# A change to a kernel

A Trainium2 kernel in raw Bass. Each change is traced through the code before it is run; then its result is given, and at the end why.

## The inputs

From the reference program:

~~~python
D_MODEL = 1024
BATCH = 1
SEQ = 1024
DEPTH = 2
GRID_W = 64
CTX_LEN = 256
HEAD_DIM = 64
ROPE_THETA = 10000.0
NORM_EPS = 1e-6
Q_BLOCK = 128
A_HEADS = 4
A_KV_HEADS = 2
B_HEADS = 4
B_QK_DIM = 32
B_V_DIM = 2 * B_QK_DIM
C_HEADS = 8
C_HEAD = 64
C_WIDTH = C_HEADS * C_HEAD
C_DECAY_LORA = 64
C_ICL_LORA = 64
C_GATE_LORA = 128
N_DIR = 2
C_GN_EPS = 64e-5
A_Q = A_HEADS * HEAD_DIM
A_KV = A_KV_HEADS * HEAD_DIM
B_Q = B_HEADS * 2 * B_QK_DIM
B_V = B_HEADS * B_V_DIM
C_SLICE = 3 * C_WIDTH + N_DIR * C_DECAY_LORA + N_DIR * C_ICL_LORA + C_GATE_LORA
IN_SPLITS = (A_Q, A_Q + A_KV, A_Q + 2 * A_KV, A_Q + 2 * A_KV + B_Q, A_Q + 2 * A_KV + 2 * B_Q, A_Q + 2 * A_KV + 2 * B_Q + B_V)
IN_WIDTH = A_Q + 2 * A_KV + 2 * B_Q + B_V + C_SLICE
MIX_WIDTH = A_HEADS * HEAD_DIM + B_HEADS * B_V_DIM + C_WIDTH
N_GROUPS = 4
EXPERTS_PER_GROUP = 8
N_EXPERTS = N_GROUPS * EXPERTS_PER_GROUP
TOP_K = 2
EXPERT_FF = 512
EXPERT_BLOCK = 128
~~~

The reference program's inputs, by name, type and shape:

~~~text
x: float32 [1, 1024, 1024]
c: float32 [1, 1024]
ctx: float32 [1, 256, 1024]
c_ctx: float32 [1024]
w_mod: float32 [2, 1024, 6144]
b_mod: float32 [2, 6144]
g_mix: float32 [2, 1024]
g_ffn: float32 [2, 1024]
w_in: float32 [2, 1024, 3200]
a_q_gain: float32 [2, 64]
a_k_gain: float32 [2, 64]
b_lq1: float32 [2, 32]
b_lk1: float32 [2, 32]
b_lq2: float32 [2, 32]
b_lk2: float32 [2, 32]
b_subln: float32 [2, 64]
c_mu: float32 [2, 1920]
c_w0: float32 [2, 2, 512]
c_w2: float32 [2, 2, 64, 512]
c_a0: float32 [2, 2, 512]
c_a2: float32 [2, 2, 64, 512]
c_g2: float32 [2, 128, 512]
c_k_k: float32 [2, 512]
c_k_a: float32 [2, 512]
c_r_k: float32 [2, 8, 64]
c_ln_w: float32 [2, 512]
c_ln_b: float32 [2, 512]
w_out: float32 [2, 1024, 1024]
r_w_group: float32 [2, 1024, 4]
r_b_group: float32 [2, 4]
r_w_expert: float32 [2, 1024, 32]
r_b_expert: float32 [2, 32]
e_w1: float32 [2, 32, 1024, 512]
e_w3: float32 [2, 32, 1024, 512]
e_w2: float32 [2, 32, 512, 1024]
g_final: float32 [1024]
~~~

## The kernel

This version passes the check below. Parts that the changes do not touch are left out, as marked.

~~~python
from contextlib import ExitStack, contextmanager
import numpy as np
import concourse.bass as bass
from concourse import mybir
F32 = mybir.dt.float32
I32 = mybir.dt.int32
U32 = mybir.dt.uint32
ALU = mybir.AluOpType
ACT = mybir.ActivationFunctionType
AX = mybir.AxisListType
ds = bass.ds
P = 128
D = 1024
DT = D // P
DEPTH = 2
SEQ = 1024
CTX = 256
TOK = SEQ + CTX
NT = TOK // P
CT = CTX // P
LT = SEQ // P
GRID_W = 64
EPS = 1e-6
HD = 64
A_Q, A_KV, B_Q, B_V = 256, 128, 256, 256
ATT = A_Q + 2 * A_KV + 2 * B_Q + B_V
CW = 512
CH = 8
# ... lines 29 to 32 left out
NG, EPG, NE, FF = 4, 8, 32, 512
# ... lines 34 to 36 left out
C = 64
NC_CTX = CTX // C
NC_LAT = SEQ // C
NZ = 2
ST = NZ * CH
PAD_ROWS = TOK + 3
SEGMENTS = {"ctx": (0, CT, 1), "lat": (CTX, LT, CTX + 2)}
def tokens_of(seg):
    return SEGMENTS[seg]
@contextmanager
def phase(nc):
    sems = []
    with ExitStack() as ctx:
        def sb(name, shape, dt=F32):
            return ctx.enter_context(nc.sbuf_tensor(nc_name(name), shape, dt))
        def sem(name):
            s = nc.alloc_semaphore(nc_name(name))
            sems.append(s)
            return s
# ... lines 56 to 62 left out
def rows(ap, start, n=P):
    return ap[ds(start, n), :]
# ... lines 65 to 76 left out
    cb, sb = table(32)
# ... lines 78 to 81 left out
    before = [i[:, None] < i[None, :], i[:, None] > i[None, :]]
# ... lines 83 to 109 left out
        self.gb = nc.dram_tensor("s_gb", [TOK, 2 * CW], F32).ap()
        self.yd = nc.dram_tensor("s_yd", [NZ, TOK, CW], F32).ap()
# ... lines 112 to 119 left out
        cond = sb("cond", [P, 2, DT])
# ... lines 121 to 132 left out
            def _(sp):
                sp.dma_start(cond[:, 0, :], ins["c"].rearrange("o (p t) -> p (o t)", t=DT)).then_inc(cond_in, 16)
                sp.dma_start(cond[:, 1, :], ins["c_ctx"].rearrange("(p t) -> p t", t=DT)).then_inc(cond_in, 16)
                sp.sem_inc(w_used, 2)
                for layer in range(DEPTH):
                    w = ins["w_mod"][layer].rearrange("(p t) n -> p t n", t=DT)
                    with sp.Fori(0, NCH // 2) as i:
                        for b in range(2):
                            n = (i * 2 + b)
                            sp.wait_ge(w_used, n + (1 + layer * NCH))
                            sp.dma_start(wt[b][:], w[:, :, ds(n * NW, NW)]).then_inc(w_in[b], 16)
                            src = ins["b_mod"][layer][ds(n * NW, NW)].partition_broadcast(2)
                            sp.dma_start(bias[b][:], src).then_inc(w_in[b], 16)
            @block.gpsimd
            def _(pool):
                pool.memset(zrow[:], 0.0).then_inc(zeroed, 1)
# ... lines 149 to 166 left out
            def _(dve):
                dve.wait_ge(sig_done, 1)
                dve.tensor_tensor(act[:].rearrange("p t j -> p j t"), cond[:], sig[:], ALU.mult).then_inc(act_done, 1)
                dve.sem_inc(stored, 32)
                for layer in range(DEPTH):
                    with dve.Fori(0, NCH // 2) as i:
                        for b in range(2):
                            n = (i * 2 + b)
                            dve.wait_ge(sums, n + (1 + layer * NCH))
                            dve.wait_ge(stored, (n + (1 + layer * NCH)) * 16)
                            dve.tensor_tensor(res[b][:], ps[0:2, b, :], bias[b][:], ALU.add).then_inc(added, 1)
            @block.tensor
            def _(pe):
                pe.wait_ge(act_done, 1)
                for layer in range(DEPTH):
                    with pe.Fori(0, NCH // 2) as i:
                        for b in range(2):
                            n = (i * 2 + b)
                            pe.wait_ge(w_in[b], (i + 1 + layer * NCH // 2) * 32)
                            if b == 0 and layer == 0:
                                pass
                            for t in range(DT):
                                mm = pe.matmul(ps[0:2, b, :], act[:, t, :], wt[b][:, t, :],
                                               start=(t == 0), stop=(t == DT - 1))
                            mm.then_inc(sums, 1)
                            pe.wait_ge(added, n + (1 + layer * NCH))
                            pe.sem_inc(w_used, 1)
NCK = [(n, min(512, IN_W - n)) for n in range(0, IN_W, 512)]
FIRST = {"ctx": 0, "lat": CT}
def input_projection_phase(nc, net, ps, layer):
    ins = net.ins
    with phase(nc) as (sb, sem):
        w = sb("w", [P, DT, IN_W])
        ident = sb("ident", [P, P])
        gain = sb("gain", [P, D])
        G = sb("G", [P, 2, D])
        S = sb("S", [P, 2, D])
# ... lines 204 to 206 left out
        small = sb("small", [P, 4])
        minus_half = sb("minus_half", [P, 1])
# ... lines 209 to 212 left out
        w_in, c_in, x_in, x_used = sem("w_in"), sem("c_in"), sem("x_in"), sem("x_used")
        mean_done, root_done, h_done = sem("mean_done"), sem("root_done"), sem("h_done")
        hT_ps, hT_done, prod, out_done, stored = (sem(n) for n in ("hT_ps", "hT_done", "prod", "out_done", "stored"))
        with nc.Block() as block:
            @block.sync
            def _(sp):
                sp.dma_start(ident[:], ins["k_ident"]).then_inc(c_in, 16)
                sp.dma_start(gain[:], ins["g_mix"][layer].partition_broadcast(P)).then_inc(c_in, 16)
                for j in range(2):
                    m = net.mod[layer][j]
                    sp.dma_start(S[:, j, :], m[0:D].partition_broadcast(P)).then_inc(c_in, 16)
                    sp.dma_start(G[:, j, :], m[D:2 * D].partition_broadcast(P)).then_inc(c_in, 16)
                sp.sem_inc(x_used, 1)
                for seg in ("ctx", "lat"):
                    r0, n, _ = tokens_of(seg)
                    with sp.Fori(0, n) as i:
                        sp.wait_ge(x_used, i + (1 + FIRST[seg]))
                        sp.dma_start(x[:], rows(net.x, i * P + r0)).then_inc(x_in, 16)
            @block.gpsimd
            def _(pool):
                pool.memset(minus_half[:], -0.5).then_inc(const_set, 1)
                pool.memset(zero[:], 0.0).then_inc(const_set, 1)
                pool.wait_ge(const_set, 2)
                if layer == 0:
                    pool.dma_start(net.ye[NE * P:].rearrange("(b p) n -> p b n", p=P),
                                   zero[:].unsqueeze(1).broadcast_to([P, OVER, D])).then_inc(ye_clear, 16)
                    pool.wait_ge(ye_clear, 16)
                for seg in ("ctx", "lat"):
                    with pool.Fori(0, tokens_of(seg)[1]) as i:
                        pool.wait_ge(mean_done, i + (1 + FIRST[seg]))
                        pool.tensor_tensor(small[:, 3:4], small[:, 1:2], minus_half[:], ALU.pow).then_inc(root_done, 1)
# ... lines 244 to 323 left out
def attention_phase(nc, net, ps, layer):
# ... lines 325 to 327 left out
    tiles_before = {"ctx": 0, "lat": CT if layer < DEPTH - 1 else 0}
    n_tiles = tiles_before["lat"] + LT
    chunks_before = {"ctx": 0, "lat": tiles_before["lat"] * HEADS}
    with phase(nc) as (sb, sem):
        ident = sb("ident", [P, P])
# ... lines 333 to 344 left out
        small = sb("small", [P, 4, 6])
# ... lines 346 to 358 left out
        c_in, v_in, lam_ready, lam_exp = sem("c_in"), sem("v_in"), sem("lam_ready"), sem("lam_exp")
        qk_in, qk_used, mean_done, root_done, qkr_done, qkr_ps, qkt_done = (
            sem(n) for n in ("qk_in", "qk_used", "mean_done", "root_done", "qkr_done", "qkr_ps", "qkt_done"))
        qs_clear, pool_step = sem("qs_clear"), sem("pool_step")
        qs_done, scores, max_done, exp_done, comb_done = (
            sem(n) for n in ("qs_done", "scores", "max_done", "exp_done", "comb_done"))
        chunk_ps, pT_done, pv_done, o_used = sem("chunk_ps"), sem("pT_done"), sem("pv_done"), sem("o_used")
        y_mean, y_root, y_done, stored = sem("y_mean"), sem("y_root"), sem("y_done"), sem("stored")
# ... lines 367 to 370 left out
        with nc.Block() as block:
# ... lines 372 to 589 left out
            def _(pe):
                pe.wait_ge(c_in, 16 * 15)
                pe.sem_inc(qkt_done, 2)
                for seg in ("ctx", "lat"):
                    with pe.Fori(0, tokens_of(seg)[1]) as i:
# ... lines 595 to 597 left out
                        for t in range(QB):
                            tr = pe.transpose(ps[:, t // 4, (t % 4) * P:(t % 4 + 1) * P],
# ... lines 600 to 608 left out
                for seg, kt in parts:
# ... lines 610 to 612 left out
                    with pe.Fori(0, tokens_of(seg)[1]) as i:
                        k = i + (1 + tiles_before[seg])
                        def turn_chunk(h, c):
# ... lines 616 to 618 left out
                            for t in range(n):
                                tr = pe.transpose(ps[:, 6, t * P:(t + 1) * P],
# ... lines 621 to 661 left out
def heads_of(ap, n=CH):
    return ap.rearrange("p (h d) -> p h d", d=HD)
def rwkv_input_phase(nc, net, ps, layer):
    ins = net.ins
    with phase(nc) as (sb, sem):
        ident = sb("ident", [P, P])
# ... lines 668 to 680 left out
        gb = sb("gb", [P, 2, CW])
        st = sb("st", [P, 5, CH])
        c_in, t_in, t_used, pf_done, lt_ps, lt_done = (sem(n) for n in
                                                       ("c_in", "t_in", "t_used", "pf_done", "lt_ps", "lt_done"))
        proj, pre_done, sig_done, ss_done, root_done, outs_done, stored = (
# ... lines 686 to 689 left out
        with nc.Block() as block:
# ... lines 691 to 711 left out
            def _(pool):
                pool.wait_ge(c_in, 160)
                for seg in ("ctx", "lat"):
                    with pool.Fori(0, tokens_of(seg)[1]) as i:
                        k = i + (1 + FIRST[seg])
                        pool.wait_ge(pf_done, k)
                        pool.tensor_tensor(kka[:], K, ka_g[:], ALU.mult).then_inc(pool_done, 1)
                        pool.tensor_tensor(rr[:], R, rk_g[:], ALU.mult).then_inc(pool_done, 1)
                        pool.wait_ge(kd_done, k)
                        pool.tensor_tensor(kd_sum[:], k_out[:, 0, :], k_out[:, 1, :], ALU.add).then_inc(pool_done, 1)
                        pool.wait_ge(pool_done, k * 4 - 1)
                        pool.tensor_tensor(rks[:], rr[:], kd_sum[:], ALU.mult).then_inc(pool_done, 1)
            @block.scalar
            def _(act):
                act.sem_inc(stored, 16 * 7)
                for seg in ("ctx", "lat"):
                    r0, n, _ = tokens_of(seg)
# ... lines 729 to 808 left out
            def _(pe):
                pe.wait_ge(c_in, 160)
                for seg in ("ctx", "lat"):
                    with pe.Fori(0, tokens_of(seg)[1]) as i:
                        k = i + (1 + FIRST[seg])
                        pe.wait_ge(pf_done, k)
                        for t in range(3):
                            tr = pe.transpose(ps[:, 0, t * P:(t + 1) * P],
# ... lines 817 to 825 left out
def scan_phase(nc, net, ps, layer):
    ins = net.ins
    PAIR = 2
    GR = PAIR * NZ
    TOP = LEVELS - 1
    with phase(nc) as (sb, sem):
        ident = sb("ident", [P, P])
# ... lines 833 to 843 left out
        G = sb("G", [P, PAIR, ST, P])
        at = sb("at", [P, 2, GR, CH, C])
        T, TT, YI = (sb(n, [P, GR, CH, C]) for n in ("T", "TT", "YI"))
        X = sb("X", [P, NZ, CH, C])
# ... lines 848 to 850 left out
        pe_step, pool_step = sem("pe_step"), sem("pool_step")
        in_sem = [sem("in_sem%d" % j) for j in range(PAIR)]
        stored = [sem("stored%d" % j) for j in range(PAIR)]
        c_in, ones_set, in_used, cums, ends, exps, end_exp, v_done, scaled = (
            sem(n) for n in ("c_in", "ones_set", "in_used", "cums", "ends", "exps", "end_exp", "v_done", "scaled"))
        turned, rac_done, kbc_done, g_ps, g_done, at_done, tt0_done = (
            sem(n) for n in ("turned", "rac_done", "kbc_done", "g_ps", "g_done", "at_done", "tt0_done"))
        t0_done, y_ps, yi_done, t_ps, t_done, tt_done, tt_ps, top_done = (
            sem(n) for n in ("t0_done", "y_ps", "yi_done", "t_ps", "t_done", "tt_done", "tt_ps", "top_done"))
        x_ps, x_done, u_ps, u_done, out_ps, out_done, s_ps, s_done = (
            sem(n) for n in ("x_ps", "x_done", "u_ps", "u_done", "out_ps", "out_done", "s_ps", "s_done"))
        segs = [("ctx", NC_CTX, 0, 0), ("lat", NC_LAT, CTX, NC_CTX)]
# ... lines 863 to 868 left out
        with nc.Block() as block:
# ... lines 870 to 887 left out
            def _(pool):
# ... lines 889 to 891 left out
                for seg, n, r0, before in segs:
                    with pool.Fori(0, n // PAIR) as i:
# ... lines 894 to 900 left out
                        for l in range(LEVELS):
                            for g in range(GR):
# ... lines 903 to 906 left out
                                elif l > 2:
                                    pool.wait_ge(y_ps, (k - 1) * (TOP * GR) + ((l - 3) * GR + g + 1))
# ... lines 909 to 912 left out
            def _(act):
                for j in range(PAIR):
                    act.sem_inc(stored[j], 32)
                for seg, n, r0, before in segs:
                    with act.Fori(0, n // PAIR) as i:
# ... lines 918 to 932 left out
                        for l in range(1, TOP):
                            for g in range(GR):
                                act.wait_ge(t_ps, (k - 1) * ((TOP - 1) * GR) + ((l - 1) * GR + g + 1))
                                act.activation(T[hi, g], bank(4 + g, hi), ACT.Copy).then_inc(t_done, 1)
                        for g in range(GR):
                            act.wait_ge(tt_ps, (k - 1) * GR + (g + 1))
                            act.activation(TT[hi, g], bank(4 + g, hi), ACT.Copy).then_inc(top_done, 1)
                        for j in range(PAIR):
                            for z in range(NZ):
                                act.wait_ge(x_ps, (k - 1) * 4 + (2 * j + z + 1))
                                act.activation(X[hi, z], bank(z, hi), ACT.Copy).then_inc(x_done, 1)
                            for z in range(NZ):
                                act.wait_ge(u_ps, (k - 1) * 4 + (2 * j + z + 1))
                                act.activation(vu[hi, j, zs(z), :], bank(2 + z, hi), ACT.Copy).then_inc(u_done, 1)
                            act.wait_ge(out_ps, k * PAIR + (j + 1))
                            act.wait_ge(stored[j], k * 32)
                            act.activation(yo[:, j].rearrange("p (z h) c -> p z (h c)", z=NZ), ps[0:C, 6:8, :],
                                           ACT.Copy).then_inc(out_done, 1)
# ... lines 951 to 958 left out
            def _(dve):
# ... lines 960 to 962 left out
                for seg, n, r0, before in segs:
                    with dve.Fori(0, n // PAIR) as i:
# ... lines 965 to 991 left out
                        for l in range(1, LEVELS):
                            for g in range(GR):
                                dve.wait_ge(y_ps, (k - 1) * (TOP * GR) + ((l - 1) * GR + g + 1))
# ... lines 995 to 1007 left out
            def _(pe):
# ... lines 1009 to 1011 left out
                for seg, n, r0, before in segs:
                    with pe.Fori(0, n // PAIR) as i:
# ... lines 1014 to 1030 left out
                        for j in range(PAIR):
                            for half, src in enumerate((rat, kbt)):
# ... lines 1033 to 1040 left out
                                for s in range(ST):
                                    tr = pe.transpose(ps[0:C, 4 * half + s // 4, (s % 4) * P:(s % 4 + 1) * P],
                                                      stc(src, j, s), ident[:])
                                tr.then_inc(turned, 1)
# ... lines 1045 to 1052 left out
                        for l in range(1, LEVELS):
                            for g in range(GR):
# ... lines 1055 to 1064 left out
                                mm.then_inc(y_ps, 1)
# ... lines 1066 to 1077 left out
                        for j in range(PAIR):
# ... lines 1079 to 1090 left out
                            for z in range(NZ):
                                pe.wait_ge(x_done, (k - 1) * 4 + (2 * j + z + 1))
                                pe.wait_ge(top_done, (k - 1) * GR + (NZ * j + z + 1))
                                pe.sem_inc(pe_step, 1)
                                for h in range(CH):
                                    mm = pe.matmul(bank(2 + z, hi)[:, h, :], TT[hi, NZ * j + z, h, :], X[hi, z, h, :],
                                                   start=True, stop=True)
                                mm.then_inc(u_ps, 1)
                            for z in range(NZ):
# ... lines 1100 to 1102 left out
                                for h in range(CH):
                                    s = CH * z + h
                                    mm = pe.matmul(bank(4 + z, slice(0, C))[:, h, :], stc(kbt, j, s), vu[:, j, s, :],
                                                   start=True, stop=True)
                                mm.then_inc(s_ps, 1)
                            pe.wait_ge(out_done, (k - 1) * PAIR + (j + 1))
                            pe.sem_inc(pe_step, 1)
                            for s in range(ST):
                                y = bank(6 + s // CH, slice(0, C))[:, s % CH, :]
                                pe.matmul(y, rac[:, j, s, 0:C], state[:, j, s // CH, s % CH, :], start=True, stop=False)
                                mm = pe.matmul(y, G[:, j, s, 0:C], vu[:, j, s, :], start=False, stop=True)
                            mm.then_inc(out_ps, 1)
# ... lines 1115 to 1122 stand in the diff
        ident = sb("ident", [P, P])
        w = sb("w", [P, DT, D])
        wr = sb("wr", [P, DT, RW])
        br = sb("br", [P, RW])
        rev = sb("rev", [P, RW])
        lnw, lnb = sb("lnw", [P, CW]), sb("lnb", [P, CW])
        gain = sb("gain", [P, D])
        GA, G, S = sb("GA", [P, 2, D]), sb("G", [P, 2, D]), sb("S", [P, 2, D])
        y = sb("y", [P, D])
        y2 = sb("y2", [P, CW])
        gb = sb("gb", [P, 2, CW])
# ... lines 1134 to 1153 stand in the diff
                bc = lambda ap: ap.partition_broadcast(P)
                sp.dma_start(ident[:], ins["k_ident"]).then_inc(c_in, 16)
                sp.dma_start(w[:], ins["w_out"][layer].rearrange("(t p) n -> p t n", p=P)).then_inc(c_in, 16)
                sp.dma_start(wr[:, :, 0:NG], ins["r_w_group"][layer].rearrange("(t p) n -> p t n", p=P)
                             ).then_inc(c_in, 16)
                sp.dma_start(wr[:, :, NG:], ins["r_w_expert"][layer].rearrange("(t p) n -> p t n", p=P)
                             ).then_inc(c_in, 16)
                sp.dma_start(br[:, 0:NG], bc(ins["r_b_group"][layer])).then_inc(c_in, 16)
                sp.dma_start(br[:, NG:], bc(ins["r_b_expert"][layer])).then_inc(c_in, 16)
                sp.dma_start(rev[:], bc(ins["k_rev"])).then_inc(c_in, 16)
                sp.dma_start(lnw[:], bc(ins["c_ln_w"][layer])).then_inc(c_in, 16)
                sp.dma_start(lnb[:], bc(ins["c_ln_b"][layer])).then_inc(c_in, 16)
                sp.dma_start(gain[:], bc(ins["g_ffn"][layer])).then_inc(c_in, 16)
                for j in range(2):
                    m = net.mod[layer][j]
# ... lines 1169 to 1211 stand in the diff
            def _(dve):
                dve.wait_ge(c_in, 16 * NCON)
# ... lines 1214 to 1228 stand in the diff
                        dve.drain()
                        dve.tensor_scalar(st[:, 1, :], st[:, 0, :], -1.0 / HD, None, ALU.mult)
                        dve.drain()
                        dve.tensor_tensor(heads_of(yc), heads_of(yc), b8(1), ALU.add)
                        dve.drain()
                        dve.tensor_tensor(ysq[:], yc, yc, ALU.mult)
                        dve.drain()
                        dve.tensor_reduce(st[:, 0, :], heads_of(ysq[:]), AX.X, ALU.add)
# ... lines 1237 to 1281 stand in the diff
                        def first_largest(v, r, top, out, at):
                            w_ = v.shape[-1]
                            dve.tensor_reduce(r1[:, top:top + 1], v, AX.X, ALU.max)
                            dve.drain()
                            c_ = sel[:, at, 0:w_]
                            dve.scalar_tensor_tensor(c_, v, r1[:, top:top + 1], r, ALU.is_equal, ALU.mult)
                            dve.drain()
                            dve.tensor_reduce(r1[:, top + 1:top + 2], c_, AX.X, ALU.max)
                            dve.drain()
                            dve.tensor_scalar(out, c_, r1[:, top + 1:top + 2], None, ALU.is_equal)
                            dve.drain()
                        pick = sel[:, 1, 0:NG]
                        first_largest(gl, rev[:, 0:NG], 0, pick, 0)
                        dve.tensor_scalar(ex[:, 0, 0:NG], gl, r1[:, 0:1], None, ALU.subtract)
                        dve.tensor_scalar(sel[:, 2, 0:NG], pick, 1.0, BIG, ALU.subtract, ALU.mult)
                        dve.drain()
                        dve.tensor_tensor(el3, el3, sel[:, 2, 0:NG].unsqueeze(2).broadcast_to([P, NG, EPG]), ALU.add)
# ... lines 1299 to 1350 stand in the diff
    n = NT - t0
    with phase(nc) as (sb, sem):
        ident, before, ones = sb("ident", [P, P]), sb("before", [P, P]), sb("ones", [P, P])
        before_e = sb("before_e", [NE, NE])
        e_row = sb("e_row", [P, NE])
        j_row = sb("j_row", [1, OVER])
        both = sb("both", [P, NT, NE])
        rank, place, w = sb("rank", [P, NT, NE]), sb("place", [P, NT, NE]), sb("w", [P, NT, NE])
        count, nov, shift = sb("count", [P, NE]), sb("nov", [P, NE]), sb("shift", [P, NE])
# ... lines 1360 to 1363 left out
        rowf = sb("rowf", [P, NT, 2])
        token = sb("token", [P, NT], I32)
        zero = sb("zero", [P, NB], I32)
        c_in, both_done, rank_ps, nov_done, novT_ps, novT_done, ov_ps, rows_done, cleared, scattered, pool_c = (
            sem(s) for s in ("c_in", "both_done", "rank_ps", "nov_done", "novT_ps", "novT_done", "ov_ps",
                             "rows_done", "cleared", "scattered", "pool_c"))
        with nc.Block() as block:
            @block.sync
            def _(sp):
                sp.dma_start(ident[:], ins["k_ident"]).then_inc(c_in, 16)
                sp.dma_start(before[:], ins["k_before"]).then_inc(c_in, 16)
                sp.dma_start(before_e[:], ins["k_before_e"]).then_inc(c_in, 16)
                sp.dma_start(e_row[:], ins["k_e_row"].partition_broadcast(P)).then_inc(c_in, 16)
                sp.dma_start(j_row[:], ins["k_j_row"].partition_broadcast(1)).then_inc(c_in, 16)
                sp.wait_ge(pool_c, 3)
                sp.dma_start(net.table.rearrange("(p b) o -> p (b o)", p=P), zero[:]).then_inc(cleared, 16)
            @block.gpsimd
            def _(pool):
                pool.memset(ones[:], 1.0).then_inc(pool_c, 1)
                pool.memset(zero[:], 0).then_inc(pool_c, 1)
                pool.iota(token[:], pattern=[[P, NT]], base=0, channel_multiplier=1).then_inc(pool_c, 1)
                pool.wait_ge(pool_c, 3)
                pool.wait_ge(cleared, 16)
                pool.wait_ge(rows_done, 1)
                for t in range(t0, NT):
                    for j in range(2):
                        pool.indirect_dma_start(net.table, bass.IndirectOffsetOnAxis(net.row[:, t, j:j + 1], 0),
                                                token[:, t:t + 1], None).then_inc(scattered, 16)
                pool.wait_ge(scattered, 16 * 2 * n)
# ... lines 1393 to 1440 left out
            def _(pe):
# ... lines 1442 to 1453 left out
                pe.transpose(ps[0:NE, 2, 0:P], nov[:], ident[:]).then_inc(novT_ps, 1)
                pe.wait_ge(novT_done, 1)
                pe.matmul(ps[:, 3, 0:NE], novT[:], before_e[:], start=True, stop=True).then_inc(ov_ps, 1)
def expert_phase(nc, net, ps, layer):
    ins = net.ins
    HF = FF // P
    with phase(nc) as (sb, sem):
        ident = sb("ident", [P, P])
# ... lines 1462 to 1465 left out
        xg = [sb(f"xg{b}", [P, D]) for b in range(2)]
# ... lines 1467 to 1471 left out
        c_in, pool_step, act_step = sem("c_in"), sem("pool_step"), sem("act_step")
# ... lines 1473 to 1475 left out
        x_in = [sem(f"x_in{b}") for b in range(2)]
        stored = [sem(f"stored{b}") for b in range(2)]
        x_ps, xT_done, up, sig, h_done, h_ps, hT_done, down, y_done = (
            sem(n) for n in ("x_ps", "xT_done", "up", "sig", "h_done", "h_ps", "hT_done", "down", "y_done"))
        UP = lambda b: 2 + 2 * b
        XB = lambda b: 6 * b
# ... lines 1482 to 1488 left out
        with nc.Block() as block:
            @block.sync
            def _(sp):
                sp.dma_start(ident[:], ins["k_ident"]).then_inc(c_in, 16)
# ... lines 1493 to 1511 left out
            def _(pool):
                pool.sem_inc(x_ps, 2)
                def pair(i, before):
                    m = i + (1 + before // 2)
                    for b in range(2):
                        q = i * 2 + (b + before + 1)
                        pool.wait_ge(x_ps, q)
                        pool.sem_inc(pool_step, 1)
# ... lines 1520 to 1522 left out
                        pool.sem_inc(pool_step, 1)
                        pool.indirect_dma_start(xg[b][:], None, net.f, bass.IndirectOffsetOnAxis(idx[b][:, 0:1], 0)
                                                ).then_inc(x_in[b], 16)
                pairs(pool, pair)
            @block.scalar
            def _(act):
                for b in range(2):
                    act.sem_inc(stored[b], 16)
                def pair(i, before):
                    m = i + (1 + before // 2)
                    for b in range(2):
                        q = i * 2 + (b + before + 1)
                        act.wait_ge(x_ps, q + 2)
                        act.activation(xT[b][:, 4:8, :], ps[:, XB(b) + 1, :].rearrange("p (t n) -> p t n", n=P),
                                       ACT.Copy).then_inc(xT_done, 1)
# ... lines 1538 to 1545 left out
                    for b in range(2):
# ... lines 1547 to 1549 left out
                        act.activation(yo[b][:], ps[:, UP(b):UP(b) + 2, :], ACT.Copy).then_inc(y_done, 1)
                        act.wait_ge(y_done, q + 2)
                        act.dma_start(rows(net.ye, (i * 2 + (b + before)) * P), yo[b][:]).then_inc(stored[b], 16)
# ... lines 1553 to 1560 left out
            def _(dve):
                def pair(i, before):
                    for b in range(2):
                        dve.wait_ge(x_ps, i * 2 + (b + before + 3))
                        dve.tensor_copy(xT[b][:, 0:4, :], ps[:, XB(b), :].rearrange("p (t n) -> p t n", n=P)
                                        ).then_inc(xT_done, 1)
                    for b in range(2):
                        dve.wait_ge(sig, i * 2 + (b + before + 1))
                        dve.tensor_tensor(sg[b][:], sg[b][:], ps[:, UP(b), :], ALU.mult)
                        dve.drain()
                        dve.tensor_tensor(h[b][:], sg[b][:], ps[:, UP(b) + 1, :], ALU.mult).then_inc(h_done, 1)
                pairs(dve, pair)
            @block.tensor
            def _(pe):
                pe.wait_ge(c_in, 16)
                pe.sem_inc(y_done, 2)
                def pair(i, before):
                    m = i + (1 + before // 2)
                    for b in range(2):
                        pe.wait_ge(x_in[b], m * 16)
                        for t in range(DT):
                            tr = pe.transpose(ps[:, XB(b) + t // 4, (t % 4) * P:(t % 4 + 1) * P],
# ... lines 1583 to 1594 left out
                    for b in range(2):
                        q = i * 2 + (b + before + 1)
                        pe.wait_ge(h_done, q)
                        for t in range(HF):
                            tr = pe.transpose(ps[:, 6 + b, t * P:(t + 1) * P], h[b][:, t:FF:HF], ident[:])
# ... lines 1600 to 1608 left out
def combine_phase(nc, net, ps, layer):
    ins = net.ins
    last = layer == DEPTH - 1
    segs = [("lat", 0)] if last else [("ctx", 0), ("lat", CT)]
    n_all = LT if last else NT
    with phase(nc) as (sb, sem):
        GA = sb("GA", [P, 2, D])
# ... lines 1616 to 1619 left out
        gate = sb("gate", [P, 2])
        small = sb("small", [P, 4])
        c_in, x_in, used, idx_done, y_in, mean_done, root_done, o_done, stored, pool_step = (
            sem(n) for n in ("c_in", "x_in", "used", "idx_done", "y_in", "mean_done", "root_done", "o_done",
                             "stored", "pool_step"))
        with nc.Block() as block:
            @block.sync
            def _(sp):
                for j in range(2):
                    sp.dma_start(GA[:, j, :], net.mod[layer][j][5 * D:6 * D].partition_broadcast(P)).then_inc(c_in, 16)
                sp.dma_start(gain[:], ins["g_final"].partition_broadcast(P)).then_inc(c_in, 16)
                sp.sem_inc(used, 1)
                for seg, before in segs:
                    r0, n, _ = tokens_of(seg)
                    with sp.Fori(0, n) as i:
                        sp.wait_ge(used, i + (1 + before))
                        sp.dma_start(x[:], rows(net.x, i * P + r0)).then_inc(x_in, 16)
            @block.gpsimd
            def _(pool):
                for seg, before in segs:
                    r0, n, _ = tokens_of(seg)
                    with pool.Fori(0, n) as i:
                        k = i + (1 + before)
                        pool.wait_ge(idx_done, k)
                        pool.sem_inc(pool_step, 1)
                        for j in range(2):
                            pool.indirect_dma_start(y[j][:], None, net.ye, bass.IndirectOffsetOnAxis(idx[j][:, 0:1], 0)
                                                    ).then_inc(y_in, 16)
            @block.scalar
            def _(act):
                act.sem_inc(stored, 16)
                for seg, before in segs:
                    r0, n, _ = tokens_of(seg)
                    with act.Fori(0, n) as i:
                        k = i + (1 + before)
                        if last:
                            act.wait_ge(mean_done, k)
                            act.activation(small[:, 2:3], small[:, 1:2], ACT.Sqrt).then_inc(root_done, 1)
                        act.wait_ge(o_done, k)
                        dst = rows(net.out[0], i * P) if last else rows(net.x, i * P + r0)
                        act.dma_start(dst, o[:]).then_inc(stored, 16)
                act.wait_ge(stored, 16 * (n_all + 1))
            @block.vector
            def _(dve):
                dve.wait_ge(c_in, 48)
                for seg, before in segs:
                    r0, n, _ = tokens_of(seg)
# ... lines 1667 to 1719 left out
def build(nc, ins, out):
    net = Net(nc, ins, out)
    with (nc.psum_tensor("ps", [P, 8, 512], F32) as ps_t, nc.sbuf_tensor("chosen", [P, NT, 2, NE], F32) as chosen,
          nc.sbuf_tensor("gate", [P, NT, 2], F32) as gate, nc.sbuf_tensor("row", [P, NT, 2], U32) as row,
          nc.sbuf_tensor("blocks", [1, OVER + 1], I32) as blocks):
        ps = ps_t[:]
        net.chosen, net.gate, net.row, net.blocks = chosen, gate, row, blocks
        steps = [lambda: modulation_phase(nc, net, ps)]
# ... lines 1728 to 1746 left out
~~~

## The check

Each version is built for the chip and then run in the instruction-level simulator with its race detector on. The run must end, and the outputs must be finite and agree with the reference within bounds. A version can fail by a data race, a semaphore race, a deadlock, NaN or inf, wrong values, a read of memory that it has not written, or a refusal by the build. The simulator fills memory that was never written with NaN and refuses most reads of bytes that still belong to an earlier tile. The race detector takes semaphore waits and drains, with what follows from them, as order. Queue order serves between TensorE's matmuls and transposes, except in the row-tile case below; on another engine it does not order a compute instruction's write after an earlier compute instruction's read, whatever the distance. It also counts as data races, when nothing orders them, two engines on one PSUM bank and 32-partition quadrant, reads included; two matmuls from different row tiles of one tiling mode into one bank and quadrant; and two Pool instructions in which different Q7 cores both read or both write the same 16 partitions, the cores being counted from each operand's start partition. A wait on an engine's compute instruction covers its earlier compute instructions. Most reads of SBUF or PSUM bytes last written under another tensor's name are refused, padding included.

## Change 1, to the kernel above

~~~diff
--- before.py
+++ after.py
@@ -1115,8 +1115,8 @@
 def mix_output_phase(nc, net, ps, layer):
     ins = net.ins
     last = layer == DEPTH - 1
-    segs = [("lat", 0)] if last else [("ctx", 0), ("lat", CT)]
-    n_all = LT if last else NT
+    T0 = CT if last else 0
+    n_all = NT - T0
     RW = NG + NE
     BIG = 1e30
     with phase(nc) as (sb, sem):
@@ -1134,20 +1134,32 @@
         ysq = sb("ysq", [P, CW])
         st = sb("st", [P, 6, CH])
         yT, fT = sb("yT", [P, DT, P]), sb("fT", [P, DT, P])
-        x, f, fs = sb("x", [P, D]), sb("f", [P, D]), sb("fs", [P, D])
+        x, f, fs, xg = sb("x", [P, D]), sb("f", [P, D]), sb("fs", [P, D]), sb("xg", [P, D])
         small = sb("small", [P, 4])
+        minus_half = sb("minus_half", [P, CH])
         lg = sb("lg", [P, RW])
         sel = sb("sel", [P, 4, RW])
         r1 = sb("r1", [P, 16])
         ex = sb("ex", [P, 2, NG + 1])
-        c_in, c_ready, y_in, y_used, x_in, x_used, x_stored = (
-            sem(n) for n in ("c_in", "c_ready", "y_in", "y_used", "x_in", "x_used", "x_stored"))
+        c_in, c_ready, y_in, y_free, x_in, x_used, x_stored = (
+            sem(n) for n in ("c_in", "c_ready", "y_in", "y_free", "x_in", "x_used", "x_stored"))
         var_done, root_done, y_done, y_ps, yT_done, prod = (
             sem(n) for n in ("var_done", "root_done", "y_done", "y_ps", "yT_done", "prod"))
         x_done, f_var, f_root, f_done, f_ps, fT_done, lg_ps, f_stored = (
             sem(n) for n in ("x_done", "f_var", "f_root", "f_done", "f_ps", "fT_done", "lg_ps", "f_stored"))
-        diff_done, exp_done = sem("diff_done"), sem("exp_done")
+        diff_done, exp_done, y_mid, y_aff, prod_used, lg_used, pool_step, half_set = (
+            sem(n) for n in ("diff_done", "exp_done", "y_mid", "y_aff", "prod_used", "lg_used", "pool_step", "half_set"))
         NCON = 16
+        def steps(eng, step):
+            lo = max(T0 + 3, CT + 1)
+            for i in range(T0 - 1, lo):
+                step(i, lambda d, i=i: T0 <= i + d < NT)
+            with eng.Fori(lo, NT - 1) as i:
+                step(i, lambda d: True)
+            for i in range(NT - 1, NT + 3):
+                step(i, lambda d, i=i: T0 <= i + d < NT)
+        def cond(i, d):
+            return 1 if isinstance(i, int) and i + d < CT else 0
         with nc.Block() as block:
             @block.sync
             def _(sp):
@@ -1169,43 +1181,70 @@
                     sp.dma_start(GA[:, j, :], bc(m[2 * D:3 * D])).then_inc(c_in, 16)
                     sp.dma_start(S[:, j, :], bc(m[3 * D:4 * D])).then_inc(c_in, 16)
                     sp.dma_start(G[:, j, :], bc(m[4 * D:5 * D])).then_inc(c_in, 16)
-                sp.sem_inc(y_used, 1)
+                sp.sem_inc(y_free, 1)
                 sp.sem_inc(x_stored, 16)
-                for seg, before in segs:
-                    r0, n, _ = tokens_of(seg)
-                    with sp.Fori(0, n) as i:
-                        k = i + (1 + before)
-                        r = i * P + r0
-                        sp.wait_ge(y_used, k)
-                        sp.dma_start(y[:, 0:CW], rows(net.y, r)[:, 0:CW]).then_inc(y_in, 16)
-                        sp.dma_start(y[:, CW:D], rows(net.yd[0], r)).then_inc(y_in, 16)
-                        sp.dma_start(y2[:], rows(net.yd[1], r)).then_inc(y_in, 16)
-                        sp.dma_start(gb[:].rearrange("p j c -> p (j c)"), rows(net.gb, r)).then_inc(y_in, 16)
-                        sp.wait_ge(x_stored, k * 16)
-                        sp.wait_ge(x_used, k)
-                        sp.dma_start(x[:], rows(net.x, r)).then_inc(x_in, 16)
+                def load_y(t):
+                    r = t * P
+                    sp.wait_ge(y_free, t + (1 - T0))
+                    sp.dma_start(y[:, 0:CW], rows(net.y, r)[:, 0:CW]).then_inc(y_in, 16)
+                    sp.dma_start(y[:, CW:D], rows(net.yd[0], r)).then_inc(y_in, 16)
+                    sp.dma_start(y2[:], rows(net.yd[1], r)).then_inc(y_in, 16)
+                    sp.dma_start(gb[:].rearrange("p j c -> p (j c)"), rows(net.gb, r)).then_inc(y_in, 16)
+                def load_x(t):
+                    sp.wait_ge(x_stored, (t + (1 - T0)) * 16)
+                    sp.wait_ge(x_used, t + (1 - T0))
+                    sp.dma_start(x[:], rows(net.x, t * P)).then_inc(x_in, 16)
+                load_y(T0)
+                with sp.Fori(T0, NT - 1) as t:
+                    load_y(t + 1)
+                    load_x(t)
+                load_x(NT - 1)
+            @block.gpsimd
+            def _(pool):
+                pool.memset(minus_half[:], -0.5).then_inc(half_set, 1)
+                pool.wait_ge(half_set, 1)
+                pool.wait_ge(c_in, 16 * NCON)
+                def step(i, tile):
+                    k = i + (1 - T0)
+                    if tile(-1):
+                        pool.wait_ge(f_var, k - 1)
+                        pool.sem_inc(pool_step, 1)
+                        pool.tensor_tensor(small[:, 2:3], small[:, 1:2], minus_half[:, 0:1], ALU.pow).then_inc(f_root, 1)
+                    if tile(1):
+                        pool.wait_ge(var_done, k + 1)
+                        pool.sem_inc(pool_step, 1)
+                        pool.tensor_tensor(st[:, 3, :], st[:, 2, :], minus_half[:], ALU.pow).then_inc(root_done, 1)
+                        yc = y[:, CW:D]
+                        pool.wait_ge(y_mid, k + 1)
+                        pool.tensor_tensor(yc, yc, lnw[:], ALU.mult).then_inc(y_aff, 1)
+                        pool.wait_ge(y_aff, k * 3 + 1)
+                        pool.tensor_tensor(yc, yc, lnb[:], ALU.add).then_inc(y_aff, 1)
+                        pool.wait_ge(y_aff, k * 3 + 2)
+                        pool.tensor_tensor(yc, yc, gb[:, 1, :], ALU.add).then_inc(y_aff, 1)
+                        pool.wait_ge(y_aff, k * 3 + 3)
+                        pool.tensor_tensor(yc, yc, gb[:, 0, :], ALU.mult).then_inc(y_done, 1)
+                steps(pool, step)
             @block.scalar
             def _(act):
                 act.sem_inc(f_stored, 16)
-                for seg, before in segs:
-                    r0, n, _ = tokens_of(seg)
-                    with act.Fori(0, n) as i:
-                        k = i + (1 + before)
-                        act.wait_ge(var_done, k)
-                        act.activation(st[:, 3, :], st[:, 2, :], ACT.Sqrt).then_inc(root_done, 1)
-                        act.wait_ge(y_ps, k * 2)
-                        act.activation(yT[:, 4:8, :], ps[:, 1, :].rearrange("p (t n) -> p t n", n=P),
-                                       ACT.Copy).then_inc(yT_done, 1)
-                        act.wait_ge(x_done, k)
-                        act.dma_start(rows(net.x, i * P + r0), x[:]).then_inc(x_stored, 16)
-                        act.wait_ge(f_var, k)
-                        act.activation(small[:, 2:3], small[:, 1:2], ACT.Sqrt).then_inc(f_root, 1)
-                        act.wait_ge(f_ps, k * 2)
-                        act.activation(fT[:, 4:8, :], ps[:, 5, :].rearrange("p (t n) -> p t n", n=P),
-                                       ACT.Copy).then_inc(fT_done, 1)
-                        act.dma_start(rows(net.f, i * P + r0), f[:]).then_inc(f_stored, 16)
-                        act.wait_ge(diff_done, k)
+                def step(i, tile):
+                    k = i + (1 - T0)
+                    if tile(-1):
+                        act.wait_ge(x_done, k - 1)
+                        act.dma_start(rows(net.x, (i - 1) * P), x[:]).then_inc(x_stored, 16)
+                        act.wait_ge(f_ps, k - 1)
+                        act.activation(fT[:], ps[:, 4:6, :].rearrange("p b (t n) -> p (b t) n", n=P), ACT.Copy
+                                       ).then_inc(fT_done, 1)
+                        act.dma_start(rows(net.f, (i - 1) * P), f[:]).then_inc(f_stored, 16)
+                    if tile(1):
+                        act.wait_ge(y_ps, k + 1)
+                        act.activation(yT[:], ps[:, 0:2, :].rearrange("p b (t n) -> p (b t) n", n=P), ACT.Copy
+                                       ).then_inc(yT_done, 1)
+                        act.sem_inc(y_free, 1)
+                    if tile(-2):
+                        act.wait_ge(diff_done, k - 2)
                         act.activation(ex[:, 1, :], ex[:, 0, :], ACT.Exp).then_inc(exp_done, 1)
+                steps(act, step)
                 act.wait_ge(f_stored, 16 * (n_all + 1))
                 act.wait_ge(x_stored, 16 * (n_all + 1))
             @block.vector
@@ -1214,15 +1253,25 @@
                 for j in range(2):
                     dve.scalar_tensor_tensor(G[:, j, :], G[:, j, :], 1.0, gain[:], ALU.add, ALU.mult)
                 dve.sem_inc(x_used, 1)
-                for seg, before in segs:
-                    r0, n, _ = tokens_of(seg)
-                    j = 1 if seg == "ctx" else 0
-                    with dve.Fori(0, n) as i:
-                        k = i + (1 + before)
-                        tile = i + r0 // P
-                        yc = y[:, CW:D]
-                        b8 = lambda q: st[:, q, :].unsqueeze(2).broadcast_to([P, CH, HD])
-                        dve.wait_ge(y_in, k * 64)
+                b8 = lambda q: st[:, q, :].unsqueeze(2).broadcast_to([P, CH, HD])
+                yc = y[:, CW:D]
+                def step(i, tile):
+                    k = i + (1 - T0)
+                    j = cond(i, -1)
+                    if tile(-1):
+                        dve.wait_ge(prod, k - 1)
+                        dve.tensor_tensor(xg[:], ps[:, 2:4, :], GA[:, j, :].rearrange("p (a n) -> p a n", a=2), ALU.mult
+                                          ).then_inc(prod_used, 1)
+                        dve.drain()
+                        dve.wait_ge(x_in, (k - 1) * 16)
+                        dve.tensor_tensor(x[:], x[:], xg[:], ALU.add).then_inc(x_done, 1)
+                        dve.drain()
+                        dve.scalar_tensor_tensor(fs[:], x[:], 1.0, x[:], ALU.mult, ALU.mult, accum_out=small[:, 0:1])
+                        dve.drain()
+                        dve.tensor_scalar(small[:, 1:2], small[:, 0:1], 1.0 / D, EPS, ALU.mult, ALU.add
+                                          ).then_inc(f_var, 1)
+                    if tile(1):
+                        dve.wait_ge(y_in, (k + 1) * 64)
                         dve.tensor_tensor(yc, yc, y2[:], ALU.add)
                         dve.drain()
                         dve.tensor_reduce(st[:, 0, :], heads_of(yc), AX.X, ALU.add)
@@ -1237,45 +1286,33 @@
                         dve.drain()
                         dve.tensor_scalar(st[:, 2, :], st[:, 0, :], 1.0 / HD, GN_EPS, ALU.mult, ALU.add
                                           ).then_inc(var_done, 1)
-                        dve.wait_ge(root_done, k)
-                        dve.reciprocal(st[:, 4, :], st[:, 3, :])
-                        dve.drain()
-                        dve.tensor_tensor(heads_of(yc), heads_of(yc), b8(4), ALU.mult)
-                        dve.drain()
-                        dve.tensor_tensor(yc, yc, lnw[:], ALU.mult)
-                        dve.drain()
-                        dve.tensor_tensor(yc, yc, lnb[:], ALU.add)
-                        dve.drain()
-                        dve.tensor_tensor(yc, yc, gb[:, 1, :], ALU.add)
-                        dve.drain()
-                        dve.tensor_tensor(yc, yc, gb[:, 0, :], ALU.mult).then_inc(y_done, 1)
-                        dve.wait_ge(y_ps, k * 2)
-                        dve.tensor_copy(yT[:, 0:4, :], ps[:, 0, :].rearrange("p (t n) -> p t n", n=P)
-                                        ).then_inc(yT_done, 1)
-                        dve.sem_inc(y_used, 1)
-                        dve.wait_ge(prod, k)
-                        dve.tensor_tensor(fs[:], ps[:, 2:4, :], GA[:, j, :].rearrange("p (a n) -> p a n", a=2), ALU.mult)
-                        dve.drain()
-                        dve.wait_ge(x_in, k * 16)
-                        dve.tensor_tensor(x[:], x[:], fs[:], ALU.add).then_inc(x_done, 1)
-                        dve.drain()
-                        dve.scalar_tensor_tensor(fs[:], x[:], 1.0, x[:], ALU.mult, ALU.mult, accum_out=small[:, 0:1])
-                        dve.drain()
-                        dve.tensor_scalar(small[:, 1:2], small[:, 0:1], 1.0 / D, EPS, ALU.mult, ALU.add
-                                          ).then_inc(f_var, 1)
-                        dve.wait_ge(f_root, k)
-                        dve.reciprocal(small[:, 3:4], small[:, 2:3])
-                        dve.drain()
-                        dve.scalar_tensor_tensor(fs[:], x[:], small[:, 3:4], G[:, j, :], ALU.mult, ALU.mult)
-                        dve.drain()
-                        dve.wait_ge(f_stored, k * 16)
+                    if tile(-1):
+                        dve.wait_ge(f_root, k - 1)
+                        dve.scalar_tensor_tensor(fs[:], x[:], small[:, 2:3], G[:, j, :], ALU.mult, ALU.mult)
+                        dve.drain()
+                        dve.sem_inc(x_used, 1)
+                        dve.wait_ge(f_stored, (k - 1) * 16)
+                        if tile(-2):
+                            dve.wait_ge(f_ps, k - 2)
                         dve.tensor_tensor(f[:], fs[:], S[:, j, :], ALU.add).then_inc(f_done, 1)
-                        dve.sem_inc(x_used, 1)
-                        dve.wait_ge(f_ps, k * 2 - 1)
-                        dve.tensor_copy(fT[:, 0:4, :], ps[:, 4, :].rearrange("p (t n) -> p t n", n=P)
-                                        ).then_inc(fT_done, 1)
-                        dve.wait_ge(lg_ps, k)
-                        dve.tensor_tensor(lg[:], ps[:, 6, 0:RW], br[:], ALU.add)
+                    if tile(1):
+                        dve.wait_ge(root_done, k + 1)
+                        dve.tensor_tensor(heads_of(yc), heads_of(yc), b8(3), ALU.mult).then_inc(y_mid, 1)
+                    if tile(-3):
+                        dve.wait_ge(exp_done, k - 3)
+                        dve.tensor_reduce(r1[:, 8:9], ex[:, 1, 0:NG], AX.X, ALU.add)
+                        dve.tensor_scalar(r1[:, 9:10], ex[:, 1, NG:NG + 1], 1.0, None, ALU.add)
+                        dve.drain()
+                        dve.tensor_tensor(r1[:, 10:11], r1[:, 8:9], r1[:, 9:10], ALU.mult)
+                        dve.drain()
+                        dve.reciprocal(r1[:, 11:12], r1[:, 10:11])
+                        dve.drain()
+                        dve.tensor_tensor(r1[:, 12:13], r1[:, 11:12], ex[:, 1, NG:NG + 1], ALU.mult)
+                        dve.drain()
+                        dve.tensor_copy(net.gate[:, ds(i - 3, 1), :], r1[:, 11:13].unsqueeze(1))
+                    if tile(-2):
+                        dve.wait_ge(lg_ps, k - 2)
+                        dve.tensor_tensor(lg[:], ps[:, 6, 0:RW], br[:], ALU.add).then_inc(lg_used, 1)
                         dve.drain()
                         gl, el = lg[:, 0:NG], lg[:, NG:]
                         el3 = el.rearrange("p (g e) -> p g e", g=NG)
@@ -1299,52 +1336,49 @@
                         dve.drain()
                         one, two = sel[:, 1, 0:NE], sel[:, 3, 0:NE]
                         first_largest(el, rev[:, NG:], 2, one, 0)
-                        dve.tensor_copy(net.chosen[:, ds(tile, 1), 0, :], one.unsqueeze(1))
+                        dve.tensor_copy(net.chosen[:, ds(i - 2, 1), 0, :], one.unsqueeze(1))
                         dve.scalar_tensor_tensor(el, one, -2.0 * BIG, el, ALU.mult, ALU.add)
                         dve.drain()
                         first_largest(el, rev[:, NG:], 4, two, 0)
-                        dve.tensor_copy(net.chosen[:, ds(tile, 1), 1, :], two.unsqueeze(1))
+                        dve.tensor_copy(net.chosen[:, ds(i - 2, 1), 1, :], two.unsqueeze(1))
                         dve.tensor_tensor(ex[:, 0, NG:NG + 1], r1[:, 4:5], r1[:, 2:3], ALU.subtract
                                           ).then_inc(diff_done, 1)
-                        dve.wait_ge(exp_done, k)
-                        dve.tensor_reduce(r1[:, 8:9], ex[:, 1, 0:NG], AX.X, ALU.add)
-                        dve.tensor_scalar(r1[:, 9:10], ex[:, 1, NG:NG + 1], 1.0, None, ALU.add)
-                        dve.drain()
-                        dve.tensor_tensor(r1[:, 10:11], r1[:, 8:9], r1[:, 9:10], ALU.mult)
-                        dve.drain()
-                        dve.reciprocal(r1[:, 11:12], r1[:, 10:11])
-                        dve.drain()
-                        dve.tensor_tensor(r1[:, 12:13], r1[:, 11:12], ex[:, 1, NG:NG + 1], ALU.mult)
-                        dve.drain()
-                        dve.tensor_copy(net.gate[:, ds(tile, 1), :], r1[:, 11:13].unsqueeze(1))
-                        dve.drain()
+                steps(dve, step)
+                dve.drain()
             @block.tensor
             def _(pe):
                 pe.wait_ge(c_in, 16 * NCON)
-                for seg, before in segs:
-                    with pe.Fori(0, tokens_of(seg)[1]) as i:
-                        k = i + (1 + before)
-                        pe.wait_ge(y_done, k)
-                        for t in range(DT):
-                            tr = pe.transpose(ps[:, t // 4, (t % 4) * P:(t % 4 + 1) * P], y[:, t * P:(t + 1) * P], ident[:])
-                            if t % 4 == 3:
-                                tr.then_inc(y_ps, 1)
-                        pe.wait_ge(yT_done, k * 2)
+                def step(i, tile):
+                    k = i + (1 - T0)
+                    if tile(0):
+                        pe.wait_ge(yT_done, k)
+                        if tile(-1):
+                            pe.wait_ge(prod_used, k - 1)
                         for c in range(2):
                             for t in range(DT):
                                 mm = pe.matmul(ps[:, 2 + c, :], yT[:, t, :], w[:, t, c * 512:(c + 1) * 512],
                                                start=(t == 0), stop=(t == DT - 1))
                         mm.then_inc(prod, 1)
-                        pe.wait_ge(f_done, k)
+                    if tile(-1):
+                        pe.wait_ge(f_done, k - 1)
                         for t in range(DT):
                             tr = pe.transpose(ps[:, 4 + t // 4, (t % 4) * P:(t % 4 + 1) * P],
                                               f[:, t * P:(t + 1) * P], ident[:])
-                            if t % 4 == 3:
-                                tr.then_inc(f_ps, 1)
-                        pe.wait_ge(fT_done, k * 2)
+                        tr.then_inc(f_ps, 1)
+                    if tile(1):
+                        pe.wait_ge(y_done, k + 1)
+                        for t in range(DT):
+                            tr = pe.transpose(ps[:, t // 4, (t % 4) * P:(t % 4 + 1) * P], y[:, t * P:(t + 1) * P],
+                                              ident[:])
+                        tr.then_inc(y_ps, 1)
+                    if tile(-1):
+                        pe.wait_ge(fT_done, k - 1)
+                        if tile(-2):
+                            pe.wait_ge(lg_used, k - 2)
                         for t in range(DT):
                             mm = pe.matmul(ps[:, 6, 0:RW], fT[:, t, :], wr[:, t, :], start=(t == 0), stop=(t == DT - 1))
                         mm.then_inc(lg_ps, 1)
+                steps(pe, step)
 def placement_phase(nc, net, ps, layer):
     ins = net.ins
     t0 = CT if layer == DEPTH - 1 else 0
~~~

### Trace

1. Hunks in order.
- Head: `segs` goes; `T0 = CT if last else 0`, `n_all = NT - T0`.
- Allocation: adds `xg` [P,1024] and `minus_half` [P,8]; `y_used` becomes `y_free`; adds `y_mid`, `y_aff`, `prod_used`, `lg_used`, `pool_step`, `half_set`; adds `steps` and `cond`.
- SP: `load_y` runs one tile ahead of `load_x`.
- Pool: new block with two `pow` ops and four affine ops on `yc`.
- ACT: loses both Sqrt; copies banks 0-1 and 4-5 whole.
- DVE: tile stages at offsets +1, -1, -3, -2; both norm reciprocals go.
- PE: offsets 0, -1, +1, -1; `y_ps` and `f_ps` rise once per tile.

2. Loop bounds. With T0=0, `lo` = max(3,3) = 3: static i = -1..2, `Fori(3, 9)` gives 3..8, static 9..12. With T0=2, `lo` = 5: static 1..4, loop 5..8, static 9..12. In the loop all of i-3..i+1 lie within T0..9: i=3 gives 0..4, i=8 gives 5..9, and T0=2 at i=5 gives 2..6. At i=9 offset +1 is off; at i=12 only -3 remains, tile 9. Each tile meets each stage once. `k = i + (1 - T0)` is the one-based number of tile i.

3. Does `cond` choose the right modulation row? T0=0 at i=1 and 2 gives tiles 0 and 1 and j=1; a loop register yields 0, and i≥3 means tile ≥2. For T0=2 the first -1 stage is i=3, tile 2, j=0. This agrees with the old ctx/lat choice. Rows `(i - 1) * P` and slots `ds(i - 2, 1)`, `ds(i - 3, 1)` are absolute tiles, equal to the old `i + r0 // P`.

4. Loads. `load_y(t)` waits `y_free >= t + (1 - T0)`: 1 from SP, then one more per tile from ACT. That increment follows a copy which may still run, since a sequencer increment is no completion. Could y be overwritten early? The copy reads PSUM, not y; before it `act.wait_ge(y_ps, k + 1)` waited for PE's last transpose of y. PE waited `y_done`, which follows Pool's reads of `gb`, which follow `y_mid` and so DVE's read of `y2`. All three buffers are free.

`load_x(t)` waits `x_stored` (16 at the first, then 16 per store) and `x_used`, raised after a drain behind the last read of `x`. Each store is issued only after the following load's predecessor completed, so no two DMAs can fill one wait.

5. Pool chain, first trip i=T0-1, k=0: waits `var_done` 1, `y_mid` 1, `y_aff` 1, 2, 3. Middle k=4: `y_aff` 13, 14, 15 after 12 from four tiles. Three increments per tile agree. The Trainium skill's GPSIMD page says consecutive Pool instructions do not form a barrier between cores; each in-place step here has its own wait, and all operands start at partition 0. `lnw` and `lnb` are covered by Pool's own wait on `c_in` 256; the printed constants number 10 + 6 = 16. `minus_half` is memset and waited on by `half_set`. `gb` reaches Pool through `y_in`, DVE and `y_mid`.

Pool touches no PSUM. `pow` with -0.5 on variance plus epsilon gives the reciprocal root, and DVE now multiplies by `st[:, 3, :]` and `small[:, 2:3]` directly, so no reciprocal is missing. The input projection already issues the same `ALU.pow` on Pool.

6. `st` and `small` reuse. DVE's next write of `st[:, 2, :]` follows its `root_done` wait; Pool's next write of `st[:, 3, :]` follows a later DVE instruction's `var_done`, which covers the earlier `b8(3)` read. `small[:, 1:2]` and `small[:, 2:3]` close alike through `f_root` and `f_var`.

7. PSUM. Banks 0-1: at step i PE transposes tile i+1 after waiting `yT_done, k`, ACT's copy of tile i. Banks 2-3: matmul of tile i waits `prod_used, k - 1`. Banks 4-5: transposes for tile i-1 follow the previous step's `fT_done` wait at k-2. Bank 6: `lg_used, k - 2` precedes the matmul of tile i-1. The skipped waits under `tile(-1)` and `tile(-2)` are first uses only. The two-bank view merges legally, since 4 × 128 = 512.

8. `yT` and `fT`. ACT writes `yT` for tile i+1 after `y_ps, k + 1`; PE placed its matmul on tile i before those transposes, so that wait covers it. `fT` for tile i-1 is written after `f_ps, k - 1`, later than PE's logit matmul of tile i-2. Ordered.

9. `f`: DVE writes tile i-1 after `f_stored, (k - 1) * 16` (16 initial plus k-2 stores) and `f_ps, k - 2`. The removed half counts of `f_ps` and `y_ps` have no remaining `k * 2` waiter.

10. DVE's own hazards. `xg` is written, drained, read, drained. `fs` is last read by the `f` add without an immediate drain; does the next step overwrite it unordered? The next `fs` write follows the drain behind `xg`. The end-of-step drain vanished: `r1[:, 11:13]` is read by the gate copy, then the logits' drains come before `r1[:, 8:9]` is written again. At i=12 the previous logits are in step 11, with drains. A last `dve.drain()` follows `steps`.

11. `ex` across tiles. `ex[:, 0]` for tile i-2 is overwritten after DVE waits `exp_done, k - 3` in the same step. ACT overwrites `ex[:, 1]` after `diff_done, k - 2`, later than the -3 reads. `r1[:, 8:13]` and `r1[:, 0:6]` are disjoint.

12. Can the rotated queues lock? In step i, DVE needs `prod` of tile i-1 (PE step i-1), then `f_root` (Pool from DVE's `f_var`), then `root_done`. PE gets `yT` from ACT step i-1, `f_done` before `y_mid`, and `y_done` from Pool after `y_mid`; ACT's `f_ps` precedes its `y_ps`, in PE's order. `lg_used` comes from DVE's tail, which waits only `exp_done` and `lg_ps`, both of step i-1. ACT's `diff_done` comes last. SP order load_y(i), load_x(i-1), load_y(i+1) is served by step i-2 for the first and by step i-1 for the other two; at the start `load_y(T0)` alone feeds i=T0-1. No cycle.

13. Space: 4 KiB + 32 bytes more; `w` 32 KiB, modulation 24 KiB and the rest sum to roughly 105 KiB, far below the limit.

14. No fault stands. The riskiest new access is Pool's in-place affine on `y[:, CW:D]`, between DVE's write and PE's read; `pool.wait_ge(y_mid, k + 1)` and `pe.wait_ge(y_done, k + 1)` close it, and `y_free` behind `y_ps` closes the reload. The forecast is that the version passes.

Verdict before the run: it passes the check (chance of passing: 88 in 100).

### Result

The version passed the check.

## Why change 1 passed

A near version read memory that it had not written, or went out of bounds:

~~~text
RuntimeError: Attempt to read data for sbuf tensor ex_2 (id: 313) accessed memory that's potentially conflicting with
  - G_5 (line 51, 
~~~

From that version to this one:

~~~diff
--- before.py
+++ after.py
@@ -1152,5 +1152,5 @@
         NCON = 16
         def steps(eng, step):
-            lo = max(T0, CT - 1) + 2 + (1 if T0 == 0 else 0)
+            lo = max(T0 + 3, CT + 1)
             for i in range(T0 - 1, lo):
                 step(i, lambda d, i=i: T0 <= i + d < NT)
~~~

The likeliest break is the hand-over from the unrolled steps to `eng.Fori(lo, NT - 1)`. Inside that loop every stage runs, since the predicate is `lambda d: True`. So the deepest stage, `tile(-3)`, needs `lo - 3 >= T0`. That rule comes from the code; the check only refuses the read that follows from breaking it.

`lo = max(T0 + 3, CT + 1)` gives 3 for `T0 = 0` and 5 for `T0 = 2`, so the first loop trip's -3 stage is tile 0 or tile 2, the first real one. The `CT + 1` term keeps the two context tiles at offset -1 in static steps, where `cond` can return 1.

The near version's expression gives 4 in both cases. For `T0 = 2` the trip i=4 has k=3, so `dve.wait_ge(exp_done, k - 3)` waits for 0 and passes, and DVE reads `ex[:, 1, 0:NG]` for the nonexistent tile 1. ACT's first `Exp` into `ex[:, 1, :]` is for tile 2; DVE raises its `diff_done` later in that same step. The bytes still carried an older tensor's data, matching the refusal that names `ex_2` against `G_5`. The message names no line of this phase, so the exact read is likely this `tensor_reduce`.

On a chip. No chip run of this version is shown, and a pass in the simulator leaves that open.

The trace in hindsight. Step 2 decided it: for `T0 = 2` it ran "i=5 gives 2..6", the bound that the near version missed by one, and for `T0 = 0` it found 0..4 at i=3. Step 3 closed the other half, the context row for tiles 0 and 1. The result agrees with steps 4 to 12 on waits, banks and deadlock in the simulator. Step 14 named Pool's affine chain as riskiest, whereas the near version broke at the loop's first trip. Step 13's "roughly 105 KiB" is an estimate, though far from the limit.

To carry over. When a loop is software-pipelined with an unguarded middle, compute its first and last trip for every start value and check that the deepest and the furthest-ahead stage name real tiles; a wait for 0 protects nothing.
